# A change to a kernel

A Trainium2 kernel in raw Bass. Each change is traced through the code before it is run; then its result is given, and at the end why.

## The inputs

From the reference program:

~~~python
D_MODEL = 2048
BATCH = 1
SEQ = 256
DEPTH = 1
MIX_WIDTH = D_MODEL
ATTN_WIDTH = MIX_WIDTH // 2
LRU_WIDTH = MIX_WIDTH - ATTN_WIDTH
HEAD_DIM = 64
N_Q_HEADS = ATTN_WIDTH // HEAD_DIM
N_KV_HEADS = 4
Q_PER_KV = N_Q_HEADS // N_KV_HEADS
WINDOW = 128
BLOCK = 128
ROPE_THETA = 10000.0
LRU_BLOCK = 64
N_LRU_BLOCKS = LRU_WIDTH // LRU_BLOCK
CONV_WIDTH = 4
CONV_PAD_LEFT = 2
CONV_PAD_RIGHT = CONV_WIDTH - 1 - CONV_PAD_LEFT
LRU_C = 8.0
PEER_HEADS = 8
PEER_QDIM = 256
PEER_HALF = PEER_QDIM // 2
N_KEYS = 128
N_EXPERTS = N_KEYS * N_KEYS
PEER_TOPK = 16
PEER_CHUNK = 128
EPS = 1e-6
NEG = -1e30
Q_COLS = N_Q_HEADS * HEAD_DIM
KV_COLS = N_KV_HEADS * HEAD_DIM
IN_COLS = Q_COLS + 2 * KV_COLS + 2 * LRU_WIDTH
DEPTH_2 = 2
N_A_LAYERS = DEPTH_2 // 2
N_B_LAYERS = DEPTH_2 - N_A_LAYERS
SSD_EXPAND = 2
SSD_D_INNER = SSD_EXPAND * D_MODEL
SSD_HEAD_DIM = 64
SSD_N_HEADS = SSD_D_INNER // SSD_HEAD_DIM
SSD_N_GROUPS = 8
SSD_HEADS_PER_GROUP = SSD_N_HEADS // SSD_N_GROUPS
def setup_inputs(seed=0):
    out = dict(first_inputs(seed))
    for name, value in second_inputs(seed + 1).items():
        if name != "x":
            out[name + "_2"] = value
    return out
def setup_inputs(seed=0):
    import zlib
    import numpy as np
    out = dict(_drawn_inputs(seed))
    spreads = {}
    factors = {'sink': 8.0,
     'fwd_ba': 8.0,
     'fwd_bx': 8.0,
     'bwd_ba': 8.0,
     'bwd_bx': 8.0,
     'g_attn_out': 4.927,
     'g_lru_out': 5.356,
     'g_ffn': 8.0,
     'ada_b_2': 6.647,
     'ln_g_2': 3.938,
     'ln_b_2': 4.016,
     'a_conv_b_2': 8.0,
     'a_D_2': 8.0,
     'a_norm_g_2': 8.0}
    for name, (base, spread) in spreads.items():
        noise = np.random.default_rng([zlib.crc32(name.encode()), seed]).standard_normal(out[name].shape)
        drawn = base * np.exp(spread * noise) if base else spread * noise
        out[name] = __import__('jax').numpy.asarray(drawn.astype(out[name].dtype))
    for name, factor in factors.items():
        out[name] = (out[name] * factor).astype(out[name].dtype)
    return out
~~~

## The kernel

This version passes the check below. Parts that the changes do not touch are left out, as marked.

~~~python
from contextlib import ExitStack
import numpy as np
import concourse.bass as bass
from concourse import mybir
ALU = mybir.AluOpType
ACT = mybir.ActivationFunctionType
AX = mybir.AxisListType
F32 = mybir.dt.float32
F32R = mybir.dt.float32r
BF16 = mybir.dt.bfloat16
U32 = mybir.dt.uint32
ds = bass.ds
P = 128
S = 256
TT = S // P
D = 2048
KC = D // P
TILE = 1024
# ... lines 19 to 24 left out
LRU = 1024
LC = LRU // P
# ... lines 27 to 32 left out
DI = 4096
SG, SN, SHEADS = 8, 128, 64
XC = DI // P
BC = XC + 2 * SG
# ... lines 37 to 46 left out
PC = Columns()
# ... lines 48 to 55 left out
CC = Columns()
# ... lines 57 to 70 left out
FIRST_BODY = {}
BODIES = 0
for _name, _n in STREAM:
    FIRST_BODY[_name] = BODIES
# ... lines 75 to 90 left out
        self.eng, self.sem, self.n = eng, sem, 0
# ... lines 92 to 98 left out
    def wait(self, back=0):
# ... lines 100 to 111 left out
def build(nc, a, out):
    ctx = ExitStack()
    with ctx:
# ... lines 115 to 119 left out
        def sem(name):
            if name not in names:
                names[name] = ctx.enter_context(nc.semaphore(name))
            return names[name]
        PS = psum("PS", [P, 8, 512])
# ... lines 125 to 136 left out
        xt_hi = sb("xt_hi", [P, KC, S], F32R)
        xt_lo = sb("xt_lo", [P, KC, S], F32R)
        raw = sb("raw", [P, 4, TILE])
        w_hi = sb("w_hi", [P, 4, TILE], F32R)
        w_lo = sb("w_lo", [P, 4, TILE], F32R)
# ... lines 142 to 146 left out
        pc = sb("pc", [P, PC.n])
# ... lines 148 to 155 left out
        ones = cc[:, CC["ones"]:CC["ones"] + P]
        mixer = ExitStack()
        rr = sb("rr", [P, 2, LC, S], F32, mixer)
        convT = sb("convT", [P, LC, S], F32, mixer)
        gateT = sb("gateT", [P, LC, S], F32, mixer)
# ... lines 161 to 171 left out
        y_hi = sb("y_hi", [P, KC, S], F32R, mixer)
        y_lo = sb("y_lo", [P, KC, S], F32R, mixer)
# ... lines 174 to 185 left out
        rstdb = xtmp
# ... lines 187 to 234 left out
        xbc = sb("xbc", [P, BC, S], F32, ssd)
# ... lines 236 to 250 left out
        zt = sb("zt", [P, 2, S], F32, ssd)
# ... lines 252 to 282 left out
        last = ExitStack()
# ... lines 284 to 294 left out
        hi_done, lo_done, tile_used = sem("hi_done"), sem("lo_done"), sem("tile_used")
# ... lines 296 to 298 left out
        xt_turned, xt_hi_done, xt_lo_done = sem("xt_turned"), sem("xt_hi_done"), sem("xt_lo_done")
        act_free, dve_free = sem("act_free"), sem("dve_free")
        ACT_BLOCKS = {"gate": 0, "w_pq": 8, "up0": 24, "up1": 56, "up2": 88, "up3": 120, "z": 152, "k2": 184, "q2": 208}
# ... lines 302 to 307 stand in the diff
        block = ctx.enter_context(nc.Block())
        def one(tensor, i):
            return tensor[:, ds(i, 1), :].rearrange("p a s -> p (a s)")
# ... lines 311 to 337 left out
        def _(sp):
            sp.dma_start(X[:, 0, :], a["x"][:, 0, :]).then_inc(x_loaded[0], 16)
            sp.dma_start(pc[:, :], a["pc"]).then_inc(params_loaded, 16)
            sp.dma_start(X[:, 1, :], a["x"][:, 1, :]).then_inc(x_loaded[1], 16)
            sp.dma_start(cc[:, :], a["cc"]).then_inc(consts_loaded, 16)
            def weight(name, j, u, half=0):
                first = name == STREAM[0][0] and type(j) is int
                if not first:
                    sp.wait_ge(lo_done, 4 * (j + FIRST_BODY[name]) + u - 3)
# ... lines 347 to 379 left out
        def _(pool):
            pool.memset(wbd[:, :, :, :], 0.0).then_inc(sem("bd_zero"), 1)
            pool.wait_ge(sem("bd_zero"), 1)
            pool.wait_ge(lo_done, 4)
# ... lines 384 to 391 left out
            def low(body, u):
                pool.wait_ge(hi_done, 4 * body + u + 1)
                pool.tensor_tensor(w_lo[:, u, :], raw[:, u, :], w_hi[:, u, :].bitcast(F32), ALU.subtract)\
                    .then_inc(lo_done, 1)
            def lows(name, start=0, end=None):
                if start == 0:
                    pool.wait_ge(lo_done, 4 * (FIRST_BODY[name] + 1))
# ... lines 399 to 458 left out
        def _(pe):
            def three(o, w_h, w_l, x_h, x_l, start, stop):
                pe.matmul(o, w_h, x_h, start=start, stop=False, skip_group_check=True)
                pe.matmul(o, w_h, x_l, start=False, stop=False, skip_group_check=True)
                return pe.matmul(o, w_l, x_h, start=False, stop=stop, skip_group_check=True)
            def block_product(name, j, b, o, source=(xt_hi, xt_lo)):
                for h in range(2):
                    u = 2 * b + h
                    pe.wait_ge(lo_done, 4 * j + (4 * FIRST_BODY[name] + u + 1))
                    for k in range(8):
                        w = slice(k * P, k * P + P)
                        last = three(o, w_hi[:, u, w], w_lo[:, u, w],
                                     source[0][:, 8 * h + k, :], source[1][:, 8 * h + k, :],
                                     h == 0 and k == 0, h == 1 and k == 7)
                    last.then_inc(tile_used, 1)
# ... lines 474 to 478 left out
            def turned_blocks(name, free, before, n, between=()):
                for h in range(2):
                    pe.wait_ge(lo_done, 4 * FIRST_BODY[name] + h + 1)
# ... lines 482 to 487 left out
                    last.then_inc(tile_used, 1)
# ... lines 489 to 509 left out
            def token_columns(tiles, body0, bank0, kpt, after=None, source=(xt_hi, xt_lo)):
                n = 16 // kpt
                for i in range(n):
                    pe.wait_ge(lo_done, tiles + (body0 * 4 + i + 1))
# ... lines 514 to 525 left out
                    last.then_inc(tile_used, 1)
# ... lines 527 to 549 left out
            def gate_unit(n):
# ... lines 551 to 554 left out
                for c in range(2):
                    last = pe.matmul(PS[:, 6 + n % 2, c * S:c * S + S], wbd[:, kind, 2 * pair + c, :],
                                     convT[:, 2 * pair + c, :], start=True, stop=True)
                last.then_inc(sem("unit_done"), 1)
            def gate_units(tile):
                if tile < 8:
                    gate_unit(2 * tile)
                    gate_unit(2 * tile + 1)
# ... lines 563 to 574 stand in the diff
                pe.wait_ge(sem("rope_done"), 1)
                for tt in range(TT):
                    for c in range(QC // P):
# ... lines 578 to 583 left out
            def scores(n):
                tt, g = steps[n]
                if n:
                    pe.wait_ge(sem("scores_read"), n)
                else:
                    pe.wait_ge(sem("qkT_done"), 2)
                for i in range(2):
                    for par in range(2):
                        h = slice(64 * par, 64 * par + 64)
                        last = pe.matmul(PS[:, par, i * S:i * S + S],
                                         qT[h, 2 * g + i, tt * P:tt * P + P], kT[h, g, :], start=True, stop=True)
                last.then_inc(sem("scores_done"), 1)
            def turn_probs(n):
                pe.wait_ge(sem("probs_done"), n + 1)
                if n:
                    pe.wait_ge(sem("pT_done"), n)
                for i in range(4):
                    for kc in range(2):
                        last = pe.transpose(PS[:, 4 + i // 2, ((i % 2) * 2 + kc) * P:((i % 2) * 2 + kc + 1) * P],
                                            pr[:, i, kc * P:kc * P + P], ident)
                last.then_inc(sem("p_turned"), 1)
            def values(n):
                tt, g = steps[n]
                pe.wait_ge(sem("pT_done"), n + 1)
                if n:
                    pe.wait_ge(sem("attn_out"), n)
                for i in range(4):
                    for kc in range(2):
                        last = pe.matmul(PS[:, 6, i * HD:i * HD + HD], pT[:, 2 * i + kc, :],
# ... lines 613 to 668 stand in the diff
            out_tile(31, (1,)).then_inc(tile_used, 1)
            pe.wait_ge(sem("x1_done"), 1)
            pe.wait_ge(sem("diag_done"), 3)
            turn(1, lambda tt: diag[:, tt, :])
            turned_blocks("w_pq", act_free, ACT_BLOCKS["w_pq"], 1)
            pe.wait_ge(sem("keys_loaded"), 16)
            pe.wait_ge(act_free, 2 + ACT_BLOCKS["w_pq"] + 16)
# ... lines 676 to 681 left out
            def up_body(name, j):
                for b in range(2):
                    pe.wait_ge(act_free, 2 * j + (ACT_BLOCKS[name] + b + 1))
# ... lines 685 to 713 left out
            def up_stage(quarter, n_before):
# ... lines 715 to 717 left out
                def spread_body(j, added=0):
                    for b in range(2):
# ... lines 720 to 722 left out
                        pe.wait_ge(act_free, 2 * j + (ACT_BLOCKS[up] + b + 1))
# ... lines 724 to 733 left out
            def down_tile(name, j, u, half, start=False, stop=False, last_block=None, rows=(1, 0)):
                pe.wait_ge(lo_done, 4 * (j + FIRST_BODY[name]) + u + 1)
                pe.wait_ge(stage_lo_done, 4 * j + (CHUNKS[name] + u + 1))
                for tt in rows:
                    if tt == 0 and last_block:
                        pe.wait_ge(act_free, last_block)
# ... lines 740 to 749 left out
            def down_stage(quarter, n_before, spreading, sums):
# ... lines 751 to 754 left out
                def body(j, half, **at_end):
                    for u in range(4):
# ... lines 757 to 759 left out
                        down_tile(down, j, u, half).then_inc(tile_used, 1)
                def first_body(half):
                    for u in range(4):
# ... lines 763 to 769 left out
                        down_tile(down, 8 * half, u, half, start=u == 0, last_block=last_block).then_inc(tile_used, 1)
# ... lines 771 to 781 left out
                for u in range(4):
                    if spreading and u < 2:
                        spread_parts(14 + u, n_before, u, 4 + 2 * u)
                    down_tile(down, 7, u, 0, stop=u == 3).then_inc(tile_used, 1)
# ... lines 786 to 797 left out
                for u in range(4 if quarter < 3 else 2):
                    down_tile(down, 15, u, 1, stop=u == 3).then_inc(tile_used, 1)
                if quarter == 3:
                    down_tile(down, 15, 2, 1, rows=(0,))
                    down_tile(down, 15, 3, 1, stop=True, rows=(0,)).then_inc(sem("first_rows"), 1)
                    down_tile(down, 15, 2, 1, rows=(1,)).then_inc(tile_used, 1)
                    down_tile(down, 15, 3, 1, stop=True, rows=(1,)).then_inc(tile_used, 1)
# ... lines 805 to 846 left out
            def first_group():
                pe.wait_ge(sem("conv_read"), 2 + XC + SG + 1)
# ... lines 849 to 867 left out
            for n in range(SHEADS):
                g, k = divmod(n, 8)
                h, b = n % 2, n // 2
                if h == 0 and b >= 2:
                    pe.wait_ge(sem("z_taken"), b - 1)
                pe.wait_ge(lo_done, 4 * FIRST_BODY["z"] + n + 1)
                for kk in range(8):
                    w = slice(kk * P, kk * P + P)
                    last = three(PS[:, z_bank[b % 2], 0:S], w_hi[:, n % 4, w], w_lo[:, n % 4, w],
                                 xt_hi[:, 8 * h + kk, :], xt_lo[:, 8 * h + kk, :],
                                 h == 0 and kk == 0, h == 1 and kk == 7)
                last.then_inc(tile_used, 1)
                if h:
                    y_pair(b)
                if n == 0:
                    pe.wait_ge(sem("ssd_ready"), 1)
                    pe.wait_ge(dve_free, 2 + DVE_BLOCKS["xbc"] + BC)
                if k == 0 and g + 1 < SG:
# ... lines 886 to 892 stand in the diff
                if i < XC:
                    pieces = [(i, g * 512, 2 * tt + g, tt) for tt in range(TT) for g in range(2)]
                else:
                    part, pair = divmod(i - XC, XC // 2)
                    pieces = [(2 * pair + k, k * 512, 4 + 2 * part + tt, tt) for k in range(2) for tt in rows]
                pe.wait_ge(stage_lo_done, CHUNKS["a_out"] + pieces[-1][0] + 1)
                for chunk, c, bank, tt in pieces:
                    y_h, y_l = (st_hi, st_lo) if chunk < 2 else (a_hi, a_lo)
                    t, o = slice(tt * P, tt * P + P), PS[:, bank, :]
                    pe.matmul(o, y_h[:, chunk, t], w_hi[:, i % 4, c:c + 512], start=chunk == 0, stop=False,
                              skip_group_check=True)
                    pe.matmul(o, y_l[:, chunk, t], w_hi[:, i % 4, c:c + 512], start=False, stop=False,
# ... lines 905 to 913 left out
            pe.wait_ge(sem("cb_done"), SG)
            pe.wait_ge(sem("xd_done"), 2 * SG)
            pe.wait_ge(sem("sums_out"), SG - 1)
            for i in range(4 * NB["a_out"] - 2):
                if i == XC:
                    pe.wait_ge(sem("z_taken"), XC)
                    pe.wait_ge(sem("sums_out"), SG)
                if i == XC + XC // 2:
                    pe.wait_ge(sem("y_added"), XC)
                    pe.wait_ge(sem("gates_out"), 1)
                norm_tile(i).then_inc(tile_used, 1)
                if i == 1:
                    pe.wait_ge(sem("y_added"), XC - 1)
                    group_sum(SG - 1, 5)
                    pe.wait_ge(sem("z_taken"), XC - 1)
# ... lines 929 to 933 left out
            norm_tile(62, (1,)).then_inc(tile_used, 1)
            norm_tile(63, (1,)).then_inc(tile_used, 1)
# ... lines 936 to 938 left out
            pe.wait_ge(act_free, 2 + ACT_BLOCKS["k2"] + 24)
# ... lines 940 to 964 left out
            def head_scores(h):
                pe.wait_ge(act_free, 2 + ACT_BLOCKS["q2"] + 3 * h + 3)
# ... lines 967 to 1014 left out
            def out_tile(i):
                part, pair = OUT_TILES[i]
                pe.wait_ge(lo_done, 4 * FIRST_BODY["b_out"] + i + 1)
                pe.wait_ge(sem("o_low"), 2 * pair + 2)
                for k in range(2):
                    chunk = 2 * pair + k
                    for tt in range(TT):
                        o, t, c = PS[:, 2 * part + tt, :], slice(tt * P, tt * P + P), slice(k * 512, k * 512 + 512)
                        pe.matmul(o, o_hi[:, chunk, t], w_hi[:, i % 4, c], start=chunk == 0, stop=False,
                                  skip_group_check=True)
                        pe.matmul(o, o_lo[:, chunk, t], w_hi[:, i % 4, c], start=False, stop=False,
                                  skip_group_check=True)
                        last = pe.matmul(o, o_hi[:, chunk, t], w_lo[:, i % 4, c], start=False, stop=chunk == DH - 1,
                                         skip_group_check=True)
                last.then_inc(tile_used, 1)
# ... lines 1030 to 1041 left out
        def _(act):
            def high(body, u, first=False):
                act.wait_ge(raw_loaded[u], 16 * (body + 1))
                if not first:
                    act.wait_ge(tile_used, 4 * body + u - 3)
                act.activation(w_hi[:, u, :], raw[:, u, :], ACT.Copy).then_inc(hi_done, 1)
            def bodies(name, evac=None, start=0, n=None, last=False):
                n = NB[name] if n is None else n
                with act.Fori(start, start + n) as j:
                    for u in range(4):
                        if not last:
                            high(j + FIRST_BODY[name] + 1, u)
                        if evac and u % 2 == 1:
                            act.wait_ge(tile_used, 4 * (j + FIRST_BODY[name]) + u + 1)
# ... lines 1056 to 1075 left out
            def root(o, i, scale, eps):
                return act.activation(o, i, ACT.Sqrt, scale=scale, bias=pc[:, PC[eps]:PC[eps] + 1])
            def first_root():
                act.activation(stat[:, 10:11], stat[:, 11:12], ACT.Sqrt)
            act.sem_inc(act_free, 2)
# ... lines 1081 to 1088 left out
            root(stat[:, 2:4], stat[:, 0:2], 1.0 / D, "eps").then_inc(sem("rms_root"), 1)
# ... lines 1090 to 1109 left out
            def decays(step):
# ... lines 1111 to 1113 left out
                if step % (2 * LC) < LC:
                    act.activation(aa[:, dr, c, :], rr[:, dr, c, :], ACT.Exp,
                                   scale=spl[:, 7, dr * LC + c:dr * LC + c + 1]).then_inc(sem("decay_taken"), 1)
                else:
                    if c == 0:
                        act.wait_ge(sem("decay_taken"), LC * (dr + 1))
                    last = act.activation(rr[:, dr, c, :], rr[:, dr, c, :], ACT.Tanh,
                                          scale=spl[:, 6, dr * LC + c:dr * LC + c + 1])
# ... lines 1122 to 1132 left out
            act.wait_ge(tile_used, 4 * f + 12)
            act.wait_ge(sem("unit_done"), 16)
            for tt in range(TT):
                act.activation(qn[:, tt, :], PS[:, 2 + 2 * tt:4 + 2 * tt, :].rearrange("p b n -> p (b n)"), ACT.Copy)\
                    .then_inc(sem("q_out"), 1)
            f = FIRST_BODY["kv"] + 1
            for i in range(8):
                high(f + i // 4, i % 4)
                if i in (3, 6):
                    dr = i // 6
                    act.wait_ge(sem("one_minus_done"), dr + 1)
                    act.activation(rr[:, dr, :, :], rr[:, dr, :, :], ACT.Sqrt,
# ... lines 1145 to 1155 stand in the diff
                if n:
                    act.wait_ge(sem("p_turned"), n)
                act.activation(sm[:, n, 1, :], sm[:, n, 1, :], ACT.Exp).then_inc(sem("sink_exp"), 1)
                for i in range(4):
                    last = act.activation(pr[:, i, :], sc[:, i, :], ACT.Exp, bias=sm[:, n, 0, i:i + 1],
                                          accum_out=sm[:, n, 2, i:i + 1])
                last.then_inc(sem("probs_done"), 1)
            def turned_probs(n):
                act.wait_ge(sem("p_turned"), n + 1)
                if n:
                    act.wait_ge(sem("pv_done"), n)
                act.activation(pT[:, :, :].rearrange("p c s -> p (c s)"), PS[:, 4:6, :].rearrange("p b n -> p (b n)"),
                               ACT.Copy).then_inc(sem("pT_done"), 1)
            def row_squares(tt):
                act.wait_ge(sem("attn_out"), 4 * tt + 4)
# ... lines 1171 to 1211 stand in the diff
                act.activation(PS[:, 2 * tt:2 * tt + 2, :].rearrange("p b n -> p (b n)"),
                               X[:, tt, half * TILE:half * TILE + TILE], ACT.Square,
# ... lines 1214 to 1224 stand in the diff
            high(f + 7, 2)
            half_squares(1, 1)
            act.wait_ge(sem("sums_added"), 1)
            root(stat[:, 2:4], stat[:, 0:2], 1.0 / D, "eps").then_inc(sem("rms_root"), 1)
            high(f + 7, 3)
            turned(1, lambda c: pc[:, PC["g_ffn"] + c:PC["g_ffn"] + c + 1])
            bodies("w_pq", lambda i, b: act.activation(
                one(pqT, i), PS[:, b, 0:S], ACT.Copy).then_inc(act_free, 1))
# ... lines 1233 to 1237 left out
            act.activation(silu_c[:, :], pc[:, PC["cond"]:PC["cond"] + KC], ACT.Silu).then_inc(sem("silu_c_done"), 1)
            first_gelu = lambda i, b: act.activation(
                one(hid0, i), PS[:, b, 0:S], ACT.Gelu_apprx_tanh).then_inc(act_free, 1)
# ... lines 1241 to 1245 left out
            act.activation(slot_gate[:, 0, :], PS[:, 4, 0:S], ACT.Copy).then_inc(sem("slot_gate_high"), 1)
            act.activation(iota2[:, :, :], cc[:, CC["iota"]:CC["iota"] + NK].unsqueeze(2).to_broadcast([P, NK, 2]),
                           ACT.Copy)
            act.activation(slotsT[:, :, :], PS[:, 2:4, 0:S], ACT.Copy).then_inc(sem("route_over"), 1)
# ... lines 1250 to 1253 left out
            def up_stage(quarter):
                f = FIRST_BODY[f"up{quarter}"]
                def gelu(i, b, body):
                    act.wait_ge(tile_used, 4 * body + 2 * b + 2)
                    act.activation(one(hid[quarter % 2], i), PS[:, b, 0:S], ACT.Gelu_apprx_tanh).then_inc(act_free, 1)
# ... lines 1259 to 1274 left out
            def down_stage(quarter, more=False):
                f = FIRST_BODY[f"down{quarter}"]
                def body(j, first_chunk):
# ... lines 1278 to 1307 left out
            root(stat[:, 2:4], stat[:, 0:2], 1.0 / D, "eps").then_inc(sem("rms_root"), 1)
# ... lines 1309 to 1313 left out
            def silu(i, b):
                act.wait_ge(sem("conv_done"), i + 1)
                act.activation(one(xbc, i), cbuf[:, b, :], ACT.Silu,
                               bias=pc[:, ds(i + PC["a_conv_b"], 1)]).then_inc(sem("conv_read"), 1)
# ... lines 1318 to 1323 left out
            act.activation(w_dt_hi[:, :, :], w_dt[:, :, :], ACT.Copy).then_inc(sem("w_dt_high"), 1)
# ... lines 1325 to 1412 left out
            for t in range(48):
# ... lines 1414 to 1416 left out
                if 27 <= t < 27 + KC:
# ... lines 1418 to 1421 left out
                    act.activation(xt2_hi[:, c, :], PS[:, 4 + c % 4, 0:S], ACT.Identity,
                                   scale=mod[:, 64 + c:65 + c], bias=mod[:, 48 + c:49 + c]).then_inc(xt_hi_done, 1)
# ... lines 1424 to 1475 left out
        def _(dve):
            link = Chain(dve, dve_link)
            def low(body, u):
                dve.wait_ge(hi_done, 4 * body + u + 1)
                dve.tensor_tensor(w_lo[:, u, :], raw[:, u, :], w_hi[:, u, :].bitcast(F32), ALU.subtract)\
                    .then_inc(lo_done, 1)
# ... lines 1482 to 1532 left out
            def row_norms(n):
                dve.wait_ge(sem("rms_root"), n)
                link(dve.reciprocal(stat[:, 12:14], stat[:, 2:4]))
                for tt in range(TT):
                    last = dve.tensor_scalar(diag[:, tt, :], ident, stat[:, 12 + tt:13 + tt], None, ALU.mult)
                last.then_inc(sem("diag_done"), 1)
# ... lines 1539 to 1603 left out
            def drive(dr):
                x = ii[:, dr, :, :]
                dve.wait_ge(sem("root_done"), dr + 1)
                link(dve.scalar_tensor_tensor(wide(x), wide(x), 0.5, wide(rr[:, dr, :, :]), ALU.mult, ALU.mult))
            def scan(dr):
                a0, u0, o0 = wide(aa[:, dr, :, :]), wide(ii[:, dr, :, :]), wide(rr[:, dr, :, :])
                if dr:
                    a0, u0, o0 = a0[:, ::-1], u0[:, ::-1], o0[:, ::-1]
                link(dve.tensor_tensor_scan(o0, a0, u0, 0.0, ALU.mult, ALU.add))
# ... lines 1613 to 1634 left out
            def maxima(n):
                tt, g = steps[n]
                dve.wait_ge(sem("scores_done"), n + 1)
                if n:
                    dve.wait_ge(sem("probs_done"), n)
                window = cw[:, CW["window"] + tt * S:CW["window"] + (tt + 1) * S].unsqueeze(1).to_broadcast([P, 4, S])
                dve.scalar_tensor_tensor(sc[:, :, :], banks(0, 2).rearrange("p (h s) -> p h s", s=S),
                                         HD ** -0.5, window, ALU.mult, ALU.add).then_inc(sem("scores_read"), 1)
                dve.wait_ge(sem("scores_read"), n + 1)
                link(dve.tensor_reduce(sm[:, n, 0, :], sc[:, :, :], AX.X, ALU.max))
                link(dve.tensor_tensor(sm[:, n, 0, :], sm[:, n, 0, :], sinkb[:, 4 * g:4 * g + 4], ALU.max))
                link(dve.tensor_tensor(sm[:, n, 1, :], sinkb[:, 4 * g:4 * g + 4], sm[:, n, 0, :], ALU.subtract))
                dve.tensor_scalar(sm[:, n, 0, :], sm[:, n, 0, :], -1.0, None, ALU.mult).then_inc(sem("max_done"), 1)
            def head_rows(n):
                tt, g = steps[n]
                dve.wait_ge(sem("probs_done"), n + 1)
                link(dve.tensor_tensor(sm[:, n, 1, :], sm[:, n, 1, :], sm[:, n, 2, :], ALU.add))
                link(dve.reciprocal(sm[:, n, 1, :], sm[:, n, 1, :]))
                dve.wait_ge(sem("pv_done"), n + 1)
                o = yn[:, tt, g * S:(g + 1) * S].rearrange("p (i r d) -> p r i d", i=2, r=2)
                dve.tensor_tensor(o, PS[:, 6, 0:S].rearrange("p (r i d) -> p r i d", r=2, i=2),
                                  sm[:, n, 1, :].rearrange("p (r i) -> p r i", r=2).unsqueeze(3)
# ... lines 1657 to 1695 stand in the diff
            f = FIRST_BODY["w_out"] + 1
# ... lines 1697 to 1708 stand in the diff
                    add_columns(t - 17, 0)
            dve.wait_ge(sem("first_rows"), 1)
            add_columns(0, 1)
            dve.wait_ge(tile_used, 4 * FIRST_BODY["w_out"] + 32)
            add_columns(1, 1)
            low(f + 7, 2)
# ... lines 1715 to 1718 left out
            row_norms(3)
# ... lines 1720 to 1817 left out
            def up_stage(quarter, n_before, next_spread=None):
# ... lines 1819 to 1821 left out
                def body(j):
# ... lines 1823 to 1868 left out
            def down_stage(quarter, n_before=0, spreading=False, sums=False, products=True, next_spread=None, more=False):
# ... lines 1870 to 1872 left out
                def body(j, first_chunk, half):
# ... lines 1874 to 1917 left out
                dve.wait_ge(tile_used, 4 * FIRST_BODY["xbc"])
# ... lines 1919 to 1924 left out
            dve.wait_ge(act_free, 2 + ACT_BLOCKS["up0"] + EB)
            dve.wait_ge(lo_done, 4 * (FIRST_BODY["up1"] + 1))
# ... lines 1927 to 1931 left out
            dve.wait_ge(act_free, 2 + ACT_BLOCKS["up3"] + EB)
# ... lines 1933 to 1953 left out
            def convolved_body(j):
                for b in range(2):
                    i = 2 * j + b
                    dve.wait_ge(tile_used, 4 * j + (4 * FIRST_BODY["xbc"] + 2 * b + 2))
# ... lines 1958 to 2007 left out
            with dve.Fori(22, NB["xbc"]) as j:
# ... lines 2009 to 2013 left out
            def mixed(n):
                g = n // 8
                dve.wait_ge(sem("decays_taken"), n + 1)
# ... lines 2017 to 2033 stand in the diff
                link(dve.tensor_tensor(sq[:, 0:2, :], sq[:, 0:2, :], sq[:, 2:4, :], ALU.add))
                dve.tensor_tensor(sq[:, 0, :], sq[:, 0, :], sq[:, 1, :], ALU.add).then_inc(sem("chunks_summed"), 1)
            def inverted_sum(g, bank=2):
                dve.wait_ge(sem("group_summed"), g + 1)
                o = rg[:, S * g:S * g + S]
                dve.tensor_scalar(o, PS[:, bank, 0:S], 1.0 / 512, LN_EPS, ALU.mult, ALU.add).then_inc(sem("sums_out"), 1)
                dve.wait_ge(sem("sums_out"), g + 1)
                dve.reciprocal(o, o).then_inc(sem("root_inverted"), 1)
            def norm_chunk(c):
# ... lines 2043 to 2045 left out
                dve.scalar_tensor_tensor(xbc[:, c, :], xbc[:, c, :], pc[:, PC["norm_g"] + c:PC["norm_g"] + c + 1],
                                         rg[:, S * g:S * g + S], ALU.mult, ALU.mult).then_inc(sem("ssd_normed"), 1)
            def chunk_low(c):
                dve.wait_ge(stage_hi_done, CHUNKS["a_out"] + c + 1)
                dve.wait_ge(sem("ssd_normed"), c + 1)
                if c < 2:
                    o, y_h = st_lo[:, c, :], st_hi[:, c, :]
                else:
                    o, y_h = a_lo[:, c, :], a_hi[:, c, :]
                dve.tensor_tensor(o, xbc[:, c, :], y_h.bitcast(F32), ALU.subtract).then_inc(stage_lo_done, 1)
            mixed(0)
# ... lines 2057 to 2064 stand in the diff
                if n % 2 == 0 and n:
                    add(n // 2 - 1)
                if k == 2 and g + 1 < SG:
                    scaled_group(g + 1)
                if k == 4 and g:
# ... lines 2070 to 2083 stand in the diff
                mod_add(84, 12, 0, 7).then_inc(sem("mod_done"), 1)
                dve.wait_ge(sem("mod_done"), 8)
                link.post(dve.tensor_scalar(mod[:, 32:48], mod[:, 32:48], 1.0, None, ALU.add))
# ... lines 2087 to 2090 left out
            def part_product(part, tt):
# ... lines 2092 to 2095 left out
                else:
                    dve.wait_ge(tile_used, 4 * f + (32, 48, 64)[part])
# ... lines 2098 to 2254 left out
            def add_part(part):
                c = slice(part * 512, part * 512 + 512)
                dve.wait_ge(tile_used, 4 * f + (7, 8, 12, 16)[part])
# ... lines 2258 to 2306 left out
def lay_out(i):
    f = np.float32
    c = np.ascontiguousarray
    def columns(v):
        return v.reshape(-1, P).T
    def blocks(w):
        n = w.shape[1] // P
        return c(w.reshape(2, 8, P, n, P).transpose(3, 0, 2, 1, 4)).reshape(2 * n, P, TILE)
# ... lines 2315 to 2317 left out
    o = {}
    o["x"] = c(i["x"].reshape(TT, P, D).transpose(1, 0, 2))
    o["q"] = c(w_in[:, :q_end]).reshape(KC, P, TILE)
# ... lines 2321 to 2328 stand in the diff
    v = i["v_emb"][0].reshape(NK, NK, 2, TILE)
    o["v_emb"] = c(v.transpose(1, 2, 0, 3)).reshape(2 * NK, P, TILE)
    o["xbc"] = blocks(a_in[:, DI:DI + BC * P])
    o["z"] = blocks(a_in[:, :DI])
    o["w_dt"] = c(a_in[:, DI + BC * P:].reshape(KC, P, SHEADS).transpose(1, 0, 2))
    w = i["a_out_w_2"][0].reshape(XC, P, D)
    narrow = w[:, :, TILE:].reshape(XC // 2, 2, P, 2, 512).transpose(3, 0, 2, 1, 4).reshape(XC, P, TILE)
    o["a_out"] = c(np.concatenate([w[:, :, :TILE], narrow]))
# ... lines 2337 to 2354 left out
    pc = np.zeros((P, PC.n), f)
# ... lines 2356 to 2419 left out
~~~

## The check

Each version is built for the chip and then run in the instruction-level simulator with its race detector on. The run must end, and the outputs must be finite and agree with the reference within bounds. A version can fail by a data race, a semaphore race, a deadlock, NaN or inf, wrong values, a read of memory that it has not written, or a refusal by the build. The simulator fills memory that was never written with NaN and refuses most reads of bytes that still belong to an earlier tile.

## Change 1, to the kernel above

~~~diff
--- before.py
+++ after.py
@@ -302,6 +302,9 @@
         DVE_BLOCKS = {"rec": 0, "xbc": 8}
         CHUNKS = {"down0": 0, "down1": 64, "down2": 128, "down3": 192, "a_out": 256}
         z_bank = (7, 4)
+        SCORES_AT = (3, 4, 6, 7, 8, 10, 11, 12)
+        TURN_AT = tuple(s + 2 for s in SCORES_AT)
+        VALUES_AT = tuple(s + 3 for s in SCORES_AT)
         PIECE_AT = {0: 0, 1: 1, 4: 2, 8: 3}
         GATE_UNITS = [(kind, pair) for kind in (0, 2, 1, 3) for pair in range(LC // 2)]
         dve_link = sem("dve_link")
@@ -563,12 +566,18 @@
             token_columns(0, FIRST_BODY["q"], 2, 1, after=gate_units)
             token_columns(0, FIRST_BODY["kv"], 0, 2)
             steps = [(tt, g) for tt in range(TT) for g in range(NKV)]
-            def gate_block(b):
-                if b < 2:
+            def gate_half(s):
+                b, h = divmod(s, 2)
+                if h == 0 and b < 2:
                     pe.wait_ge(sem("q_out"), 2)
-                else:
+                elif h == 0:
                     pe.wait_ge(act_free, ACT_BLOCKS["gate"] + b + 1)
-                block_product("gate", b // 2, b % 2, PS[:, 2 + b % 2, 0:S])
+                pe.wait_ge(lo_done, 4 * FIRST_BODY["gate"] + s + 1)
+                for k in range(8):
+                    w = slice(k * P, k * P + P)
+                    last = three(PS[:, 2 + b % 2, 0:S], w_hi[:, s % 4, w], w_lo[:, s % 4, w],
+                                 xt_hi[:, 8 * h + k, :], xt_lo[:, 8 * h + k, :], h == 0 and k == 0, h == 1 and k == 7)
+                last.then_inc(tile_used, 1)
             def turn_heads():
                 pe.wait_ge(sem("q_out"), 2)
                 pe.wait_ge(sem("unit_read"), 16)
@@ -613,56 +622,53 @@
                                          kvn[:, kc, NKV * HD + g * HD:NKV * HD + g * HD + HD],
                                          start=kc == 0, stop=kc == 1, skip_group_check=True)
                 last.then_inc(sem("pv_done"), 1)
-            for b in range(8):
-                gate_block(b)
-                if b == 0:
+            for s in range(16):
+                gate_half(s)
+                if s == 2:
                     turn_heads()
-                if b >= 3:
-                    values(b - 3)
-                if b >= 2:
-                    turn_probs(b - 2)
-                if b >= 1:
-                    scores(b - 1)
-            values(5)
-            turn_probs(6)
-            scores(7)
-            values(6)
-            turn_probs(7)
-            pe.wait_ge(sem("lru_squared"), 1)
-            for c in range(LC):
-                last = pe.matmul(PS[:, 7, 0:S], ones, rr[:, 1, c, :], start=c == 0, stop=c == LC - 1)
-            last.then_inc(sem("lru_summed"), 1)
-            values(7)
+                if s in VALUES_AT:
+                    values(VALUES_AT.index(s))
+                if s in TURN_AT:
+                    turn_probs(TURN_AT.index(s))
+                if s in SCORES_AT:
+                    scores(SCORES_AT.index(s))
+            def recurrent_sum():
+                pe.wait_ge(sem("y_low"), LC)
+                pe.wait_ge(sem("lru_squared"), 1)
+                for c in range(LC):
+                    last = pe.matmul(PS[:, 7, 0:S], ones, rr[:, 1, c, :], start=c == 0, stop=c == LC - 1)
+                last.then_inc(sem("lru_summed"), 1)
             def out_tile(t, rows=range(TT)):
                 half, m = t // 16, t % 16
                 pe.wait_ge(lo_done, 4 * FIRST_BODY["w_out"] + t + 1)
                 if half == 0:
                     pe.wait_ge(sem("y_low"), m + 1)
-                chunk = (m + LC) % KC
                 for tt in rows:
                     for g in range(2):
                         o = PS[:, 4 * half + 2 * tt + g, :]
                         t_, c = slice(tt * P, tt * P + P), slice(g * 512, g * 512 + 512)
-                        pe.matmul(o, y_hi[:, chunk, t_], w_hi[:, t % 4, c], start=m == 0, stop=False,
+                        pe.matmul(o, y_hi[:, m, t_], w_hi[:, t % 4, c], start=m == 0, stop=False,
                                   skip_group_check=True)
-                        pe.matmul(o, y_lo[:, chunk, t_], w_hi[:, t % 4, c], start=False, stop=False,
+                        pe.matmul(o, y_lo[:, m, t_], w_hi[:, t % 4, c], start=False, stop=False,
                                   skip_group_check=True)
-                        last = pe.matmul(o, y_hi[:, chunk, t_], w_lo[:, t % 4, c], start=False, stop=m == 15,
+                        last = pe.matmul(o, y_hi[:, m, t_], w_lo[:, t % 4, c], start=False, stop=m == 15,
                                          skip_group_check=True)
                 return last
-            pe.wait_ge(act_free, 2 + ACT_BLOCKS["gate"] + 8)
-            pe.wait_ge(sem("scores_read"), 8)
-            for t in range(4):
-                out_tile(t).then_inc(tile_used, 1)
             pe.wait_ge(sem("diag_done"), 2)
-            pe.wait_ge(sem("lru_root"), 1)
             for c in range(LC):
                 for tt in range(TT):
                     last = pe.matmul(PS[:, 4 + c // 2, (c % 2) * S + tt * P:(c % 2) * S + tt * P + P],
                                      yn[:, tt, c * P:c * P + P], diag[:, tt, :], start=True, stop=True)
-            last.then_inc(sem("y_turned"), 1)
-            for t in range(4, 30):
+                if c % 2:
+                    last.then_inc(sem("y_turned"), 1)
+            pe.wait_ge(act_free, 2 + ACT_BLOCKS["gate"] + 8)
+            pe.wait_ge(sem("scores_read"), 8)
+            for t in range(30):
+                if t == 16:
+                    pe.wait_ge(sem("lru_root"), 1)
                 out_tile(t).then_inc(tile_used, 1)
+                if t == 4:
+                    recurrent_sum()
             out_tile(30, (0,))
             out_tile(31, (0,)).then_inc(sem("first_rows"), 1)
             out_tile(30, (1,)).then_inc(tile_used, 1)
@@ -886,7 +892,7 @@
                     turn_group(g + 1)
                 if k == 4 and g + 1 < SG:
                     cb_group(g + 1)
-                if k == 5 and g:
+                if k == (6 if g + 1 < SG else 5) and g:
                     group_sum(g - 1)
             def norm_tile(i, rows=range(TT)):
                 pe.wait_ge(lo_done, 4 * FIRST_BODY["a_out"] + i + 1)
@@ -1145,11 +1151,12 @@
                                    bias=pc[:, PC["tiny"]:PC["tiny"] + 1]).then_inc(sem("root_done"), 1)
             act.wait_ge(tile_used, 4 * f + 4)
             act.activation(kvn[:, :, :], PS[:, 0:2, :], ACT.Copy).then_inc(sem("kv_out"), 1)
-            def gate_block(b):
-                body = FIRST_BODY["gate"] + b // 2
-                for u in (2 * (b % 2), 2 * (b % 2) + 1):
-                    high(body + 1, u)
-                act.wait_ge(tile_used, 4 * body + 2 * (b % 2) + 2)
+            def gate_half(s):
+                b, h = divmod(s, 2)
+                high(FIRST_BODY["gate"] + s // 4 + 1, s % 4)
+                if h == 0:
+                    return
+                act.wait_ge(tile_used, 4 * FIRST_BODY["gate"] + s + 1)
                 act.activation(gateT[:, b, :], PS[:, 2 + b % 2, 0:S], ACT.Copy).then_inc(act_free, 1)
             def probs(n):
                 act.wait_ge(sem("max_done"), n + 1)
@@ -1171,41 +1178,36 @@
                 act.activation(y_scrap, yn[:, tt, :], ACT.Square, accum_out=stat[:, tt:tt + 1])\
                     .then_inc(sem("y_squared"), 1)
             y_scrap = kT[:, :, :].rearrange("p g s -> p (g s)")
-            for b in range(8):
-                gate_block(b)
-                if b == 0:
+            for s in range(16):
+                gate_half(s)
+                if s == 2:
                     act.wait_ge(sem("qk_turned"), 1)
                     act.activation(qT[:, :, :].rearrange("p c s -> p (c s)"),
                                    PS[:, 4:8, :].rearrange("p b n -> p (b n)"), ACT.Copy).then_inc(sem("qkT_done"), 1)
                     act.activation(kT[:, :, :].rearrange("p c s -> p (c s)"),
                                    PS[:, 0:2, :].rearrange("p b n -> p (b n)"), ACT.Copy).then_inc(sem("qkT_done"), 1)
-                if b >= 2:
-                    turned_probs(b - 2)
-                if b >= 1:
-                    probs(b - 1)
-            act.wait_ge(act_free, 2 + ACT_BLOCKS["gate"] + 8)
-            flat_gate = gateT[:, :, :].rearrange("p c s -> p (c s)")
-            act.activation(flat_gate, flat_gate, ACT.Gelu_apprx_tanh).then_inc(sem("gate_done"), 1)
-            turned_probs(6)
-            probs(7)
-            act.wait_ge(sem("y_mixed"), 1)
-            act.activation(rr[:, 1, :, :], convT[:, :, :], ACT.Square).then_inc(sem("lru_squared"), 1)
-            turned_probs(7)
-            act.wait_ge(sem("lru_summed"), 1)
-            root(rstdb[:, 0, :], PS[:, 7, 0:S], 1.0 / LRU, "eps").then_inc(sem("lru_root"), 1)
-            act.wait_ge(sem("scores_done"), 8)
-            row_squares(0)
-            def recurrent_high(c):
-                act.wait_ge(sem("y_lru_done"), c + 1)
-                act.activation(y_hi[:, LC + c, :], convT[:, c, :], ACT.Copy).then_inc(sem("y_high"), 1)
-            for c in range(4):
-                recurrent_high(c)
+                if s in TURN_AT:
+                    turned_probs(TURN_AT.index(s))
+                if s in SCORES_AT:
+                    probs(SCORES_AT.index(s))
+                if s == 13:
+                    first_root()
+                    act.wait_ge(sem("scores_done"), 8)
+                    row_squares(0)
             act.wait_ge(sem("y_squared"), 1)
             row_squares(1)
             act.wait_ge(sem("y_squared"), 2)
             root(stat[:, 2:4], stat[:, 0:2], 1.0 / QC, "eps").then_inc(sem("rms_root"), 1)
-            for c in range(4, LC):
-                recurrent_high(c)
+            for c in range(LC):
+                act.wait_ge(sem("y_turned"), c // 2 + 1)
+                act.activation(y_hi[:, c, :], PS[:, 4 + c // 2, (c % 2) * S:(c % 2) * S + S], ACT.Copy,
+                               scale=pc[:, PC["g_attn"] + c:PC["g_attn"] + c + 1]).then_inc(sem("y_high"), 1)
+            act.wait_ge(act_free, 2 + ACT_BLOCKS["gate"] + 8)
+            flat_gate = gateT[:, :, :].rearrange("p c s -> p (c s)")
+            act.activation(flat_gate, flat_gate, ACT.Gelu_apprx_tanh).then_inc(sem("gate_done"), 1)
+            def recurrent_high(c):
+                act.wait_ge(sem("y_lru_done"), c + 1)
+                act.activation(y_hi[:, LC + c, :], convT[:, c, :], ACT.Copy).then_inc(sem("y_high"), 1)
             f = FIRST_BODY["w_out"] + 1
             def half_squares(tt, half, before=0):
                 act.wait_ge(sem("x_half"), before + 2 * half + tt + 1)
@@ -1214,11 +1216,14 @@
                                accum_out=stat[:, 14 * half + tt:14 * half + tt + 1]).then_inc(sem("x_squared"), 1)
             for t in range(30):
                 high(f + t // 4, t % 4)
-                if t == 3:
-                    act.wait_ge(sem("y_turned"), 1)
+                if t == 1:
+                    act.wait_ge(sem("y_mixed"), 1)
+                    act.activation(rr[:, 1, :, :], convT[:, :, :], ACT.Square).then_inc(sem("lru_squared"), 1)
+                if t == 4:
+                    act.wait_ge(sem("lru_summed"), 1)
+                    root(rstdb[:, 0, :], PS[:, 7, 0:S], 1.0 / LRU, "eps").then_inc(sem("lru_root"), 1)
                     for c in range(LC):
-                        act.activation(y_hi[:, c, :], PS[:, 4 + c // 2, (c % 2) * S:(c % 2) * S + S], ACT.Copy,
-                                       scale=pc[:, PC["g_attn"] + c:PC["g_attn"] + c + 1]).then_inc(sem("y_high"), 1)
+                        recurrent_high(c)
                 if t in (20, 21):
                     half_squares(t - 20, 0)
             half_squares(0, 1)
@@ -1657,39 +1662,30 @@
                                   .to_broadcast([P, 2, 2, HD]), ALU.mult).then_inc(sem("attn_out"), 1)
             def both_directions():
                 link(dve.tensor_tensor(rr[:, 0, :, :], rr[:, 0, :, :], rr[:, 1, :, :], ALU.add))
-            gate_work = {1: lambda: scan(0), 2: lambda: drive(1), 3: lambda: scan(1), 4: both_directions}
-            for b in range(8):
-                for u in (2 * (b % 2), 2 * (b % 2) + 1):
-                    low(FIRST_BODY["gate"] + b // 2 + 1, u)
-                if b >= 1:
-                    maxima(b - 1)
-                if b >= 3:
-                    head_rows(b - 3)
-                if b in gate_work:
-                    gate_work[b]()
+            gate_work = {2: lambda: scan(0), 5: lambda: drive(1), 8: lambda: scan(1), 14: both_directions}
+            for s in range(16):
+                low(FIRST_BODY["gate"] + s // 4 + 1, s % 4)
+                if s in VALUES_AT:
+                    head_rows(VALUES_AT.index(s))
+                if s in SCORES_AT:
+                    maxima(SCORES_AT.index(s))
+                if s in gate_work:
+                    gate_work[s]()
+            row_norms(2)
+            for c in range(LC):
+                dve.wait_ge(sem("y_high"), c + 1)
+                dve.scalar_tensor_tensor(y_lo[:, c, :], PS[:, 4 + c // 2, (c % 2) * S:(c % 2) * S + S],
+                                         pc[:, PC["g_attn"] + c:PC["g_attn"] + c + 1],
+                                         y_hi[:, c, :].bitcast(F32), ALU.mult, ALU.subtract).then_inc(sem("y_low"), 1)
             dve.wait_ge(sem("gate_done"), 1)
             dve.tensor_tensor(convT[:, :, :], rr[:, 0, :, :], gateT[:, :, :], ALU.mult).then_inc(sem("y_mixed"), 1)
-            head_rows(5)
-            maxima(7)
-            head_rows(6)
-            dve.wait_ge(sem("lru_root"), 1)
-            link(dve.reciprocal(rstdb[:, 1, :], rstdb[:, 0, :]))
             def recurrent_scaled(c):
                 dve.scalar_tensor_tensor(convT[:, c, :], convT[:, c, :], pc[:, PC["g_lru"] + c:PC["g_lru"] + c + 1],
                                          rstdb[:, 1, :], ALU.mult, ALU.mult).then_inc(sem("y_lru_done"), 1)
             def recurrent_low(c):
-                dve.wait_ge(sem("y_high"), c + 1)
+                dve.wait_ge(sem("y_high"), LC + c + 1)
                 dve.tensor_tensor(y_lo[:, LC + c, :], convT[:, c, :], y_hi[:, LC + c, :].bitcast(F32), ALU.subtract)\
                     .then_inc(sem("y_low"), 1)
-            for c in range(4):
-                recurrent_scaled(c)
-            head_rows(7)
-            for c in range(4):
-                recurrent_scaled(4 + c)
-                recurrent_low(c)
-            row_norms(2)
-            for c in range(4, LC):
-                recurrent_low(c)
             def add_columns(tt, half):
                 x = X[:, tt, half * TILE:half * TILE + TILE]
                 dve.tensor_tensor(x, x, banks(4 * half + 2 * tt, 2), ALU.add).then_inc(sem("x_half"), 1)
@@ -1697,12 +1693,13 @@
             for t in range(30):
                 low(f + t // 4, t % 4)
                 if t == 4:
+                    dve.wait_ge(sem("lru_root"), 1)
+                    link(dve.reciprocal(rstdb[:, 1, :], rstdb[:, 0, :]))
+                    recurrent_scaled(0)
                     for c in range(LC):
-                        dve.wait_ge(sem("y_high"), LC + c + 1)
-                        dve.scalar_tensor_tensor(y_lo[:, c, :], PS[:, 4 + c // 2, (c % 2) * S:(c % 2) * S + S],
-                                                 pc[:, PC["g_attn"] + c:PC["g_attn"] + c + 1],
-                                                 y_hi[:, c, :].bitcast(F32), ALU.mult, ALU.subtract)\
-                            .then_inc(sem("y_low"), 1)
+                        if c + 1 < LC:
+                            recurrent_scaled(c + 1)
+                        recurrent_low(c)
                 if t in (17, 18):
                     if t == 17:
                         dve.wait_ge(tile_used, 4 * FIRST_BODY["w_out"] + 16)
@@ -2017,17 +2014,18 @@
                 dve.wait_ge(sem("cb_done"), g + 1)
                 e = ex[:, n % 4, :]
                 dve.tensor_tensor(e, e, cbm[:, g % 2, :], ALU.mult).then_inc(sem("mixed"), 1)
+            def gate(c):
+                dve.wait_ge(act_free, c + (2 + ACT_BLOCKS["z"] + 1))
+                z = zt[:, c % 2, :]
+                dve.scalar_tensor_tensor(z, z, 1.0, PS[:, z_bank[c % 2], 0:S], ALU.add, ALU.mult)\
+                    .then_inc(sem("z_taken"), 1)
             def add(c):
                 dve.wait_ge(sem("y_product"), 2 * c + 2)
                 dve.scalar_tensor_tensor(xbc[:, c, :], xbc[:, c, :], pc[:, PC["skip"] + c:PC["skip"] + c + 1],
                                          PS[:, 5 + c % 2, 0:S], ALU.mult, ALU.add).then_inc(sem("y_added"), 1)
-                dve.wait_ge(act_free, c + (2 + ACT_BLOCKS["z"] + 1))
-                z = zt[:, c % 2, :]
-                dve.scalar_tensor_tensor(z, z, 1.0, PS[:, z_bank[c % 2], 0:S], ALU.add, ALU.mult)\
-                    .then_inc(sem("z_taken"), 1)
                 dve.wait_ge(sem("y_added"), c + 1)
                 dve.wait_ge(sem("z_taken"), c + 1)
-                dve.scalar_tensor_tensor(xbc[:, c, :], xbc[:, c, :], 0.5, z, ALU.mult, ALU.mult)\
+                dve.scalar_tensor_tensor(xbc[:, c, :], xbc[:, c, :], 0.5, zt[:, c % 2, :], ALU.mult, ALU.mult)\
                     .then_inc(sem("y_gated"), 1)
             def chunk_sums(g):
                 dve.wait_ge(sem("group_squared"), g + 1)
@@ -2057,8 +2055,15 @@
             dve.wait_ge(lo_done, 4 * (FIRST_BODY["z"] + 1))
             for n in range(SHEADS):
                 g, k = divmod(n, 8)
+                if n % 2 == 0 and n:
+                    gate(n // 2 - 1)
                 if n + 1 < SHEADS:
                     mixed(n + 1)
+                if n == 62:
+                    chunk_low(0)
+                    chunk_low(1)
+                if n == 63:
+                    inverted_sum(SG - 2)
                 low(FIRST_BODY["z"] + n // 4 + 1, n % 4)
                 if n % 4:
                     ada_product("z", n // 4, n % 4 - 1, ada_z, ada_acc_z)
@@ -2070,14 +2075,12 @@
                     chunk_sums(g - 1)
                 if k == 6 and g + 1 < SG:
                     masked_group(g + 1)
-                if k == 7 and g:
+                if k == 7 and g and g < SG - 1:
                     inverted_sum(g - 1)
                 if n in (59, 60, 61):
                     norm_chunk(2 * n - 118)
                     norm_chunk(2 * n - 117)
-                if n == 62:
-                    chunk_low(0)
-                    chunk_low(1)
+            gate(XC - 1)
             add(XC - 1)
             chunk_sums(SG - 1)
             def modulation_done():
@@ -2321,8 +2324,7 @@
     o["kv"] = c(w_in[:, q_end:kv_end].reshape(8, 2, P, 512).transpose(0, 2, 1, 3)).reshape(8, P, TILE)
     o["gate"] = blocks(w_in[:, kv_end:kv_end + LRU])
     o["rec"] = blocks(w_in[:, kv_end + LRU:])
-    w = i["w_out"][0].reshape(KC, P, 2, TILE)
-    o["w_out"] = c(np.concatenate([w[LC:], w[:LC]]).transpose(2, 0, 1, 3)).reshape(2 * KC, P, TILE)
+    o["w_out"] = c(i["w_out"][0].reshape(KC, P, 2, TILE).transpose(2, 0, 1, 3)).reshape(2 * KC, P, TILE)
     o["w_pq"] = blocks(i["w_pq"][0])
     u = i["u_emb"][0].reshape(NK, NK, 2, 8, P)
     o["u_emb"] = c(u.transpose(1, 2, 4, 3, 0)).reshape(2 * NK, P, TILE)
~~~

### Trace

1. Hunks, in order.
- a. Constants: SCORES_AT = 3,4,6,7,8,10,11,12; TURN_AT = 5,6,8,9,10,12,13,14; VALUES_AT = 6,7,9,10,11,13,14,15.
- b. PE `gate_block` becomes `gate_half(s)`: banks 2/3, slot s%4, `lo_done`, `tile_used`.
- c. PE attention loop over s; `turn_heads` at s=2; the bank-7 sum becomes `recurrent_sum`, after out tile 4; chunk index m; the y turn into banks 4-7 moves before the out tiles; `y_turned` counts 4; `lru_root` waited at t=16.
- d. PE `group_sum(g-1)` at k=6, except g=7.
- e. ACT `gate_half`.
- f. ACT loop: `first_root`, `row_squares(0)` at s=13; attention `y_hi` copies, then Gelu.
- g. ACT w_out loop: Square at t=1; LRU root and `recurrent_high` at t=4.
- h. DVE loop over s; `row_norms(2)`, attention `y_lo`, `y_mixed`.
- i. DVE recurrent work at t=4.
- j. DVE `add` split into `gate` and `add`.
- k. DVE z loop: `gate` early; `chunk_low(0/1)` and `inverted_sum(6)` ahead of `low`.
- l. Tail `gate(XC-1)`.
- m. `w_out` without rotation.

2. Gate counts. With F = `FIRST_BODY["gate"]`, PE half s waits `lo_done` ≥ 4F+s+1 and raises `tile_used` to 4F+s+1. ACT `high(F+s//4+1, s%4)` waits 4·body+u−3 = 4F+s+1, the same half. Bank reuse at b=2 waits `act_free` ≥ 3, the copy of block 0 (2 preset plus 1). Counts agree.

3. Cycle in the attention loop? Per engine at step s: PE runs gate_half, values, turn_probs, scores; ACT high, turned_probs, probs; DVE low, head_rows, maxima. At s=3: PE `scores(0)` needs `qkT_done` 2 from ACT s=2; DVE `maxima(0)` follows low(3); ACT `probs(0)` follows. At s=6: `values(0)` needs `pT_done` 1 (ACT s=5); `turn_probs(1)` needs `probs_done` 2 (s=4); `scores(2)` needs `scores_read` 2 (s=4). At s=15: `values(7)` needs `pT_done` 8 (s=14) and `attn_out` 7 (s=14). `turned_probs(n)` needs `pv_done` n, given at VALUES_AT[n−1] ≤ TURN_AT[n], and PE issues values before turn_probs. `probs(n)` needs `p_turned` n: TURN_AT[n−1] is 5,6,8,9,10,12,13 against SCORES_AT[n] 4,6,7,8,10,11,12. For n=1, ACT `probs(1)` stands at s=4 and waits `act.wait_ge(sem("p_turned"), n)` = 1, which PE gives at s=5.

4. Does that close a cycle? PE at s=5 first runs `gate_half(5)`, waiting `lo_done` ≥ 4F+6. DVE low at step s raises `lo_done` for body F+1+s//4, to 4F+4+s+1, four tiles ahead. So 4F+6 came at DVE s=1. `turn_probs(0)` needs `probs_done` 1 (ACT s=3). PE reaches it without ACT s=4 finishing. Before it, `scores(1)` at s=4 needs `scores_read` 1 (DVE s=3). No cycle here.

5. The same lag at even s with a bank wait. `probs(2)` at s=6 needs `turn_probs(1)` at s=6: fine. `probs(3)` at s=7 needs `turn_probs(2)` at PE s=8, behind `gate_half(8)`: b=4 waits `act_free` ≥ 5, the copy of block 2 at ACT s=5. `values` is absent at s=8; `turn_probs(2)` needs `probs_done` 3, `pT_done` 2 (s=6). Met. `probs(4)` at s=8 needs PE s=9: `values(2)` there needs `pT_done` 3, given by `turned_probs(2)` at ACT s=8 before `probs(4)`, and `attn_out` 2 (DVE s=7, needing `pv_done` 2 from PE s=7). Met. `probs(6)` at s=11 needs PE s=12: `gate_half(12)` wants `act_free` 7 (ACT s=9), `turn_probs(5)` wants `pT_done` 5 (s=10). `probs(7)` at s=12 needs PE s=13: `values(5)` wants `pT_done` 6 (ACT s=12, earlier), `attn_out` 5 (DVE s=11). All met; the loop ends.

6. `sm`, `sc`, `pr` hazards. `maxima(n)` waits `probs_done` n before rewriting `sc`; `probs(n)` waits `p_turned` n before rewriting `pr`; bank 6 is guarded by `attn_out` n, banks 4-5 by `pT_done`. `turn_probs(0)` writes banks 4-5 after `probs_done` 1, which descends from `qkT_done` 2.

7. ACT s=13. `row_squares(0)` waits `attn_out` 4 (DVE s=10) and overwrites `kT` after `scores_done` 8. `first_root` reads `stat[:, 11:12]` and writes column 10; its writer and other uses are left out. Its read of column 11 shares nothing with the accumulators in columns 0-1.

8. The y turn into banks 4-7 waits `diag_done` 2, which follows `rms_root` 2, `row_squares(1)` and `attn_out` 8; that covers bank 6 and, through `pT_done` 8, banks 4-5. ACT copies chunk c after `y_turned` c//2+1, a finished bank.

9. Bank collision between ACT and DVE? DVE chunk c waits `y_high` c+1 only. DVE then reads bank 4+c//2 for c=0 while ACT may read the same bank for c=1. The Trainium skill, page "PSUM — Partial Sum Buffer", states that two engines on one bank and quadrant collide, reads included. The passing code waited `y_high` LC+c+1 after per-chunk copies in exactly this arrangement, which does not make it safe on silicon. It shows only that this read pair went through the stated check; the change adds no write to it. Exposure unchanged, noted as risk.

10. w_out loop. Out tiles 0-7 need `y_low` 1-8, attention chunks, matching unrotated `w_out` rows. `recurrent_sum` waits `y_low` 8 (bank 7 read finished) and `lru_squared` (ACT t=1, needing `tile_used` of tile 1 and `y_mixed`). Tiles 4-7 were prepared by lows t=0-3. ACT t=4 root, DVE t=4 `low` then `lru_root`: `high` precedes the root. Tile 8 waits `y_low` 9. Half 1 writes banks 4-7 after `lru_root` and `y_low` 16. The Square overwrites `rr[:, 1]` after `y_mixed`, behind the linked `both_directions`. `recurrent_low` waits `y_high` LC+c+1, which follows `y_lru_done` c+1.

11. `zt` reuse. ACT's write of `zt[:, c%2]` is left out, so its guard is unseen. Formerly `z_taken` c+1 already came before the last read of z, so that guard cannot have been `z_taken` alone unless chained through PE: PE waits `z_taken` b−1, then ACT rewrites slot b%2. Old: `z_taken` c+1 fired one instruction before the gated read, with a 16×3 matmul block between; still unordered, so another guard is needed there. New: `gate(c)` at n=2c+2, `add(c)` in the same trip. PE tile 2c+7.. waits `lo_done` from later lows, but block c+2 needs lows four trips older. The deciding ACT lines are not printed.

12. z tail. `gate(c)` needs ACT's z block c, after PE tile 2c+1, which needs `mixed` up to 2c+1 (DVE n=2c). `chunk_sums(g-1)` at k=4; `group_sum` at k=6 or 5; `inverted_sum` at k=7. For n=63, `inverted_sum(6)` needs PE n=61. `chunk_low(0/1)` at n=62 wait ACT `stage_hi_done` before `low(62)`; `ssd_normed` came at n=59; ACT's placement is left out. `gate(31)` precedes `add(31)`.

13. Weighing. No printed cycle or unordered write was found. The riskiest new access is `recurrent_sum` writing bank 7, closed by `pe.wait_ge(sem("y_low"), LC)`. Open: the unseen `zt` guard and `first_root`. The forecast is a pass.

Verdict before the run: it passes the check (chance of passing: 66 in 100).

### Result

The version failed with a data race.

~~~text
PsumBankConflict: PSUM bank conflict (core 0): DVE READ(PS) and the earlier Activation READ(PS) both use PSUM bank 4, partitions 0-31, and nothing orders them: the earlier instruction is Activation instruction #214 and engine DVE is only synchronized with Activation instructions through #213.
Prior Instruction I-14209 : ACT Activation wait:S[y_turned]>=1 out=[dt.float32r@y_hi_set+256:[[4096, 128], [1, 256]]] in=[dt.float32@PS_set+2304:[[4096, 128], [1, 256]], 0, dt.float32@pc_set+81:[[607, 128], [1, 1]], 0] func=ActivationFunctionType.Copy  update:S[y_high]++1
Current Instruction I-17979 : DVE TensorScalarPtr wait:S[y_high]>=1 out=[dt.float32r@y_lo_set:[[4096, 128], [1, 256]]] in=[dt.float32@PS_set+2048:[[4096, 128], [1, 256]], dt.float32@pc_set+80:[[607, 128], [1, 1]], dt.float32@y_hi_set:[[4096, 128], [1, 256]]] op0=AluOpType.mult reverse0=False op1=AluOpType.subtract reverse1=False apply_transpose=False is_tensor_scalar_addr=False is_scalar_tensor_tensor=True is_tensor_tensor_scan=False negate_second_output=False  update:S[y_low]++1
~~~

## Trying a fix

The message pairs DVE's y_lo read for chunk 0 (PS_set+2048, wait y_high>=1) with ACT's copy of chunk 1 (PS_set+2304, out y_hi_set+256): the two halves of bank 4. DVE waits `c + 1`, so for every even c ACT's copy of chunk c+1 is unordered with it. Step 9 named this pair but wrongly called the exposure unchanged. Formerly ACT made all eight copies at t=3, before `high` at t=4; DVE's `low` at t=4 waited that `hi_done` before reading PSUM. Moving the y_lo loop to directly after `row_norms(2)` removed that order. DVE must wait for both copies of its bank: `2 * (c // 2) + 2`, that is 2, 2, 4, 4, 6, 6, 8, 8. The same line covers banks 5, 6 and 7.

~~~diff
--- before.py
+++ after.py
@@ -1674,5 +1674,5 @@
             row_norms(2)
             for c in range(LC):
-                dve.wait_ge(sem("y_high"), c + 1)
+                dve.wait_ge(sem("y_high"), 2 * (c // 2) + 2)
                 dve.scalar_tensor_tensor(y_lo[:, c, :], PS[:, 4 + c // 2, (c % 2) * S:(c % 2) * S + S],
                                          pc[:, PC["g_attn"] + c:PC["g_attn"] + c + 1],
~~~

DVE enters a bank only after both ACT reads of it, while ACT has moved to another bank. ACT's eight copies wait only `y_turned`, never `y_low`, so the larger count adds no cycle; the eighth count comes before any recurrent copy. `y_low` still orders the later writes of banks 4 to 7. The remaining risk is a hidden second fault, likeliest in the z loop, where ACT's guard of `zt` and its chunk copies are left out. Chance of passing: 74 in 100.

The patched version passed the check.

The pass confirms the count `2 * (c // 2) + 2`; the patched version was not run on a chip. The patch cures the fault and asks for no more order than the bank needs: it gives up only DVE's read of an even chunk beside ACT's copy of its odd neighbour, which was the fault. The forecast's worry about `zt` rests on left-out lines, and the pass settles it only for the stated check.

## Why change 1 failed

The deciding rule is in the Trainium skill, page "PSUM — Partial Sum Buffer": two engines on one bank and quadrant collide, reads against reads and disjoint columns included. The old wait `LC + c + 1` was itself per chunk; `low(f + t // 4, t % 4)` in front of it supplied the order. By that page a chip is harmed when the reads overlap: status 1004 and wrong data in the reads.

The trace in hindsight. Step 9 named the exact pair and the right rule, then dismissed both: "The passing code waited `y_high` LC+c+1 after per-chunk copies in exactly this arrangement" and "Exposure unchanged". It compared the one explicit wait and took the surroundings as equal. In the new place the reads follow `row_norms(2)`, whose `rms_root` wait names an ACT instruction issued before the copies. That "the change adds no write to it" was beside the point, as the step itself had said that reads collide.

Step 13 therefore named the wrong riskiest access. The deciding counts of steps 2, 4 and 5 hold. Step 12 says that PE tile 2c+1 needs `mixed` up to 2c+1, which the printed lines do not bear out: `last.then_inc(tile_used, 1)` stands before `y_pair(b)`, so that count does not wait for the block's own pair; the slip had no part in the failure. The lines behind the open points, the `zt` guard and `first_root`, are the same in the patched version; its pass settles nothing about the chip.

To carry over. When a block that reads or writes PSUM moves, list every wait that preceded it in its old place on that engine, indirect ones through another semaphore included. Where two chunks share a bank, check that each access of one engine to that bank, reads too, is ordered before or after each access of the other engine that touches a common 32-partition quadrant.
